# A change to a kernel

A Trainium2 kernel in Tile. Each change is traced through the code before it is run; then its result is given, and at the end why.

## The inputs

From the reference program:

~~~python
D_MODEL = 1024
BATCH = 1
SEQ = 512
DEPTH = 2
HEAD_DIM = 64
D_RNN = D_MODEL // 2
H_RNN = D_RNN // HEAD_DIM
RNN_BLOCK = D_RNN // H_RNN
CONV_W = 4
RG_C = 8.0
H_FOX = (D_MODEL // 2) // HEAD_DIM
FOX_W = H_FOX * HEAD_DIM
H_SB = D_MODEL // HEAD_DIM
SB_W = H_SB * HEAD_DIM
D_FF = 11 * D_MODEL // 4
Q_BLOCK = 128
RMS_EPS = 1e-6
N_EVEN = (DEPTH + 1) // 2
N_ODD = DEPTH // 2
HY_IN = 2 * D_RNN + 3 * FOX_W + H_FOX
HY_MIX = D_RNN + FOX_W
kernel_name = "hybrid_rglru_fox_stickbreak_macaron"
_drawn_inputs = setup_inputs
def setup_inputs(seed: int = 0) -> dict:
    key = jax.random.key(seed)
    ks = jax.random.split(key, 20)
    f32 = jnp.float32
    def nrm(k, shape, fan_in):
        return jax.random.normal(k, shape, f32) * (fan_in ** -0.5)
    a0 = jax.random.uniform(ks[9], (N_EVEN, D_RNN), f32, 0.9, 0.999)
    return {
        "x": jax.random.normal(ks[0], (BATCH, SEQ, D_MODEL), f32),
        "ffn_norm": 1.0 + 0.05 * jax.random.normal(ks[1], (DEPTH, 2, D_MODEL), f32),
        "ffn_w_in": nrm(ks[2], (DEPTH, 2, D_MODEL, 2 * D_FF), D_MODEL),
        "ffn_w_out": nrm(ks[3], (DEPTH, 2, D_FF, D_MODEL), D_FF),
        "mix_norm": 1.0 + 0.05 * jax.random.normal(ks[4], (DEPTH, D_MODEL), f32),
        "hy_w_in": nrm(ks[5], (N_EVEN, D_MODEL, HY_IN), D_MODEL),
        "rg_conv_w": nrm(ks[6], (N_EVEN, CONV_W, D_RNN), CONV_W),
        "rg_conv_b": 0.02 * jax.random.normal(ks[7], (N_EVEN, D_RNN), f32),
        "rg_gate_w": nrm(ks[8], (N_EVEN, 2, H_RNN, RNN_BLOCK, RNN_BLOCK), RNN_BLOCK),
        "rg_gate_b": 0.02 * jax.random.normal(ks[10], (N_EVEN, 2, D_RNN), f32),
        "rg_lambda": jnp.log(a0) - jnp.log1p(-a0),
        "fox_fgate_b": jax.random.uniform(ks[11], (N_EVEN, H_FOX), f32, 1.0, 4.0),
        "fox_qk_norm": 1.0 + 0.05 * jax.random.normal(ks[12], (N_EVEN, 2, HEAD_DIM), f32),
        "hy_w_out": nrm(ks[13], (N_EVEN, HY_MIX, D_MODEL), HY_MIX),
        "sb_w_qkv": nrm(ks[14], (N_ODD, D_MODEL, 3 * SB_W), D_MODEL),
        "sb_w_out": nrm(ks[15], (N_ODD, SB_W, D_MODEL), SB_W),
    }
def setup_inputs(seed=0):
    import zlib
    import numpy as np
    out = dict(_drawn_inputs(seed))
    spreads = {}
    factors = {'rg_conv_b': 2.729, 'rg_gate_b': 28.57, 'fox_qk_norm': 4.743}
    for name, (base, spread) in spreads.items():
        noise = np.random.default_rng([zlib.crc32(name.encode()), seed]).standard_normal(out[name].shape)
        drawn = base * np.exp(spread * noise) if base else spread * noise
        out[name] = __import__('jax').numpy.asarray(drawn.astype(out[name].dtype))
    for name, factor in factors.items():
        out[name] = (out[name] * factor).astype(out[name].dtype)
    return out
~~~

## The kernel

This version passes the check below.

~~~python
from contextlib import ExitStack
import numpy as np
import concourse.bass as bass
import concourse.tile as tile
from concourse import mybir
from concourse._compat import with_exitstack
from concourse.masks import make_identity
F32 = mybir.dt.float32
F32R = mybir.dt.float32r
AF = mybir.ActivationFunctionType
ALU = mybir.AluOpType
AX = mybir.AxisListType
P = 128
S = 512
D = 1024
KT = D // P
DFF = 2816
NF = DFF // P
NB = S // P
HD = 64
H_FOX = 8
H_SB = 16
EPS = 1e-6
NEG = -1.0e30
PSUM = bass.MemoryType.PSUM
G0 = 0
CW0 = 48
CB0 = 64
GB0 = 68
LA0 = 76
QK0 = 80
FB0 = 82
NPAR = 83
@with_exitstack
def kernel_body(ctx: ExitStack, tc: tile.TileContext, x, par, ffn_in, ffn_out,
                      hy_ug, hy_qkv, hy_f, rg_w, hy_out, sb_qk, sb_v, sb_out, out):
    nc = tc.nc
    V, A, G, T, SY = nc.vector, nc.scalar, nc.gpsimd, nc.tensor, nc.sync
    const = ctx.enter_context(tc.tile_pool(name="const", bufs=1))
    state = ctx.enter_context(tc.tile_pool(name="state", bufs=1))
    wp = ctx.enter_context(tc.tile_pool(name="wp", bufs=1))
    ps = ctx.enter_context(tc.tile_pool(name="ps", bufs=1, space=PSUM))
    def psum(tag, bufs):
        return ps.tile([P, S], F32, tag=tag, bufs=bufs, name=tag)
    def pmm():
        return psum("mm", 4)
    par_sb = const.tile([P, NPAR], F32, name="par_sb")
    SY.dma_start(out=par_sb, in_=par)
    def pcol(c):
        return par_sb[:, c:c + 1]
    ident = const.tile([P, P], F32, name="ident")
    make_identity(nc, ident)
    identr = const.tile([P, P], F32R, name="identr")
    V.tensor_copy(out=identr, in_=ident)
    mhalf = const.tile([P, 16], F32, name="mhalf")
    V.memset(mhalf, -0.5)
    ones = const.tile([P, 1], F32, name="ones")
    V.memset(ones, 1.0)
    zero = const.tile([P, 1], F32, name="zero")
    V.memset(zero, 0.0)
    mask_c = const.tile([P, P], F32R, name="mask_c")
    mask_s = const.tile([P, P], F32R, name="mask_s")
    xT = [state.tile([P, S], F32, name=f"x{k}") for k in range(KT)]
    xh = [None] * KT
    xl = [None] * KT
    def split(src, n, name, between=None):
        raw = wp.tile([P, D], F32, tag="raw", bufs=3, name="raw_" + name)
        hi = wp.tile([P, D], F32R, tag="hi", bufs=4, name="hi_" + name)
        lo = wp.tile([P, D], F32R, tag="lo", bufs=4, name="lo_" + name)
        step = n if between is None else n // len(between)
        for i, c in enumerate(range(0, n, step)):
            cs = slice(c, c + step)
            SY.dma_start(out=raw[:, cs], in_=src[:, cs])
            if between is not None:
                between[i]()
            A.copy(out=hi[:, cs], in_=raw[:, cs])
            V.tensor_tensor(out=lo[:, cs], in0=raw[:, cs], in1=hi[:, cs].bitcast(F32), op=ALU.subtract)
        return hi, lo
    def mm3(pt, pairs, start=True):
        n = len(pairs)
        for i, ((ah, al), (bh, bl)) in enumerate(pairs):
            T.matmul(out=pt, lhsT=ah, rhs=bh, start=(start and i == 0), stop=False)
            T.matmul(out=pt, lhsT=ah, rhs=bl, start=False, stop=False)
            T.matmul(out=pt, lhsT=al, rhs=bh, start=False, stop=(i == n - 1))
    def cols(w, k, c0=0, n=P, width=P):
        return tuple(t[:, k * width + c0:k * width + c0 + n] for t in w)
    acc = [None]
    def prep(k, g, first=False):
        sq = state.tile([P, S], F32, tag="sq", bufs=1, name="sq")
        if first:
            G.tensor_tensor(out=sq, in0=xT[k], in1=xT[k], op=ALU.mult)
        else:
            A.activation(out=sq, in_=xT[k], func=AF.Square)
        xh[k] = state.tile([P, S], F32R, tag=f"xh{k}", name=f"xh{k}")
        xl[k] = state.tile([P, S], F32R, tag=f"xl{k}", name=f"xl{k}")
        gc = pcol(G0 + g * KT + k)
        A.activation(out=xh[k], in_=xT[k], func=AF.Identity, scale=gc)
        V.scalar_tensor_tensor(out=xl[k], in0=xT[k], scalar=gc, in1=xh[k].bitcast(F32),
                               op0=ALU.mult, op1=ALU.subtract)
        if k == 0:
            acc[0] = state.tile([P, S], F32, tag="acc", bufs=1, name="acc")
            G.tensor_copy(out=acc[0], in_=sq)
        else:
            (V if first else G).tensor_tensor(out=acc[0], in0=acc[0], in1=sq, op=ALU.add)
    def rstd(need_bcast=True):
        pt = psum("t", 2)
        for tb in range(NB):
            T.matmul(out=pt[:, tb:tb + 1], lhsT=acc[0][:, tb * P:(tb + 1) * P], rhs=ones,
                     start=True, stop=True)
        rt = state.tile([P, NB], F32, tag="rt", bufs=2, name="rt")
        V.tensor_scalar(out=rt, in0=pt[:, :NB], scalar1=1.0 / D, scalar2=EPS, op0=ALU.mult, op1=ALU.add)
        G.tensor_tensor(out=rt, in0=rt, in1=mhalf[:, :NB], op=ALU.pow)
        pb = psum("t", 2)
        for tb in range(NB):
            T.transpose(out=pb[:, tb * P:(tb + 1) * P], in_=rt[:, tb:tb + 1].broadcast_to([P, P]),
                        identity=ident)
        rb = state.tile([P, S], F32, tag="rb", bufs=1, name="rb")
        A.copy(out=rb, in_=pb)
        return rt, rb
    def xp(k, sl=slice(None)):
        return (xh[k][:, sl], xl[k][:, sl])
    def proj(w, pt):
        mm3(pt, [(cols(w, k), xp(k)) for k in range(KT)])
    def ffn(f, g_next, last=False, between=None):
        with ExitStack() as es:
            gp = es.enter_context(tc.tile_pool(name=f"ffn{f}", bufs=1))
            gh, gl = [], []
            rb = None
            for j in range(NF):
                pa, pb = pmm(), pmm()
                proj(split(ffn_in[f, j, 0], D, "wa", between if j == 0 else None), pa)
                if j == 0:
                    _, rb = rstd()
                proj(split(ffn_in[f, j, 1], D, "wb"), pb)
                a = gp.tile([P, S], F32, tag="a", bufs=2, name="a")
                b = gp.tile([P, S], F32, tag="b", bufs=2, name="b")
                V.tensor_tensor(out=a, in0=pa, in1=rb, op=ALU.mult)
                A.activation(out=a, in_=a, func=AF.Silu)
                V.tensor_tensor(out=b, in0=pb, in1=rb, op=ALU.mult)
                V.tensor_tensor(out=b, in0=b, in1=a, op=ALU.mult)
                h = gp.tile([P, S], F32R, name=f"gh{j}")
                l = gp.tile([P, S], F32R, name=f"gl{j}")
                A.copy(out=h, in_=b)
                V.tensor_tensor(out=l, in0=b, in1=h.bitcast(F32), op=ALU.subtract)
                gh.append(h)
                gl.append(l)
                if f == 0 and j == 3:
                    channel_consts()
            for d in range(KT):
                po = pmm()
                pairs = []
                for c in range(0, NF, KT):
                    n = min(KT, NF - c)
                    w = split(ffn_out[f, d, :, c * P:(c + n) * P], n * P, "wo")
                    pairs += [(cols(w, k), (gh[c + k], gl[c + k])) for k in range(n)]
                mm3(po, pairs)
                V.scalar_tensor_tensor(out=xT[d], in0=po, scalar=0.5, in1=xT[d], op0=ALU.mult, op1=ALU.add)
                if last:
                    SY.dma_start(out=out[d], in_=xT[d])
                else:
                    prep(d, g_next)
    kap = const.tile([P, 4], F32, name="kap")
    gq = const.tile([P, 2], F32, name="gq")
    def channel_consts():
        t4 = [const.tile([P, 4], F32, name=f"t4{i}") for i in range(4)]
        la = par_sb[:, LA0:LA0 + 4]
        A.activation(out=t4[0], in_=la, func=AF.Abs)
        A.activation(out=t4[1], in_=t4[0], func=AF.Sigmoid)
        A.activation(out=kap, in_=t4[0], func=AF.Sigmoid, scale=-1.0)
        log1p_exp(t4[1], kap, t4[2], t4[3])
        V.tensor_scalar(out=t4[0], in0=la, scalar1=-1.0, scalar2=0.0, op0=ALU.mult, op1=ALU.max)
        V.tensor_tensor(out=kap, in0=kap, in1=t4[0], op=ALU.add)
        V.tensor_scalar(out=kap, in0=kap, scalar1=-4.0, scalar2=None, op0=ALU.mult)
        V.tensor_scalar(out=gq[:, 0:1], in0=pcol(QK0), scalar1=HD ** -0.5, scalar2=None, op0=ALU.mult)
        V.tensor_copy(out=gq[:, 1:2], in_=pcol(QK0 + 1))
    def log1p_exp(sp, sm, ww, pp):
        V.tensor_scalar(out=sp, in0=sp, scalar1=1.0, scalar2=None, op0=ALU.add)
        V.reciprocal(out=sp, in_=sp)
        V.tensor_tensor(out=sm, in0=sm, in1=sp, op=ALU.mult)
        V.tensor_tensor(out=ww, in0=sm, in1=sm, op=ALU.mult)
        V.tensor_scalar(out=pp, in0=ww, scalar1=1.0 / 17.0, scalar2=None, op0=ALU.mult)
        for q in range(15, 2, -2):
            V.scalar_tensor_tensor(out=pp, in0=pp, scalar=1.0 / q, in1=ww, op0=ALU.add, op1=ALU.mult)
        V.scalar_tensor_tensor(out=sm, in0=pp, scalar=1.0, in1=sm, op0=ALU.add, op1=ALU.mult)
        V.tensor_scalar(out=sm, in0=sm, scalar1=2.0, scalar2=None, op0=ALU.mult)
    def hybrid(g_next):
        with ExitStack() as es:
            mp = es.enter_context(tc.tile_pool(name="hy", bufs=1))
            def wk(name, dt=F32):
                return mp.tile([P, S + 4], dt, tag="wk", bufs=10, name=name)
            rt = rb = None
            y = []
            def y_tile():
                return tuple(mp.tile([P, S], F32R, tag="y", bufs=16, name="y") for _ in range(2))
            wg = []
            def gate_weights():
                raw = wp.tile([P, 2, 4, P], F32, tag="raw", bufs=3, name="wg_raw")
                G.memset(raw, 0.0)
                for hb in range(2):
                    sl = slice(hb * HD, (hb + 1) * HD)
                    SY.dma_start(out=raw[sl, :, :, sl], in_=rg_w[hb])
                wg.extend(mp.tile([P, 2, 4, P], F32R, tag=f"t{c}1", name=f"wg{c}") for c in "hl")
                A.copy(out=wg[0], in_=raw)
                V.tensor_tensor(out=wg[1], in0=raw, in1=wg[0].bitcast(F32), op=ALU.subtract)
            def rnn_in(i):
                nonlocal rt, rb
                pu = pmm()
                proj(split(hy_ug[i], D, "wu"), pu)
                if i == 0:
                    rt, rb = rstd()
                pg = pmm()
                proj(split(hy_ug[4 + i], D, "wgt"), pg)
                u = wk("u")
                G.memset(u[:, 0:3], 0.0)
                V.tensor_tensor(out=u[:, 3:3 + S], in0=pu, in1=rb, op=ALU.mult)
                gs = wk("gs")[:, :S]
                V.tensor_tensor(out=gs, in0=pg, in1=rb, op=ALU.mult)
                return u, gs
            def rnn_conv(i, u):
                xc = wk("xc")[:, :S]
                A.activation(out=xc, in_=u[:, 3:3 + S], func=AF.Identity, scale=pcol(CW0 + 4 * i + 3),
                             bias=pcol(CB0 + i))
                for j in range(3):
                    V.scalar_tensor_tensor(out=xc, in0=u[:, j:j + S], scalar=pcol(CW0 + 4 * i + j), in1=xc,
                                           op0=ALU.mult, op1=ALU.add)
                ch = wk("ch", F32R)[:, :S]
                cl = wk("cl", F32R)[:, :S]
                A.copy(out=ch, in_=xc)
                V.tensor_tensor(out=cl, in0=xc, in1=ch.bitcast(F32), op=ALU.subtract)
                return xc, ch, cl
            def rnn_gelu(gs):
                ge = wk("ge")[:, :S]
                A.activation(out=ge, in_=gs, func=AF.Square)
                V.tensor_scalar(out=ge, in0=ge, scalar1=0.044715, scalar2=1.0, op0=ALU.mult, op1=ALU.add)
                V.tensor_tensor(out=ge, in0=ge, in1=gs, op=ALU.mult)
                A.activation(out=ge, in_=ge, func=AF.Sigmoid, scale=2.0 * (2.0 / np.pi) ** 0.5)
                V.tensor_tensor(out=ge, in0=ge, in1=gs, op=ALU.mult)
                return ge
            def rnn_rec(i, xc, ch, cl, ge):
                pr, pi = pmm(), pmm()
                for g, pt in ((0, pr), (1, pi)):
                    mm3(pt, [((wg[0][:, g, i], wg[1][:, g, i]), (ch, cl))])
                r = wk("r")[:, :S]
                ig = wk("ig")[:, :S]
                A.activation(out=r, in_=pr, func=AF.Sigmoid, bias=pcol(GB0 + i))
                A.activation(out=ig, in_=pi, func=AF.Sigmoid, bias=pcol(GB0 + 4 + i))
                A.activation(out=r, in_=r, func=AF.Tanh, scale=kap[:, i:i + 1])
                V.tensor_tensor(out=ig, in0=ig, in1=xc, op=ALU.mult)
                rec = wk("rec")[:, :S]
                a = wk("dec")[:, :S]
                V.tensor_scalar(out=rec, in0=r, scalar1=-1.0, scalar2=1.0, op0=ALU.mult, op1=ALU.add)
                V.reciprocal(out=rec, in_=rec)
                V.scalar_tensor_tensor(out=a, in0=r, scalar=1.0, in1=rec, op0=ALU.add, op1=ALU.mult)
                A.activation(out=r, in_=r, func=AF.Sqrt, scale=-4.0)
                V.tensor_tensor(out=ig, in0=ig, in1=rec, op=ALU.mult)
                V.tensor_tensor(out=r, in0=r, in1=ig, op=ALU.mult)
                V.tensor_tensor_scan(out=rec, data0=a, data1=r, initial=0.0, op0=ALU.mult, op1=ALU.add)
                V.tensor_tensor(out=rec, in0=rec, in1=ge, op=ALU.mult)
                yh, yl = y_tile()
                A.copy(out=yh, in_=rec)
                V.tensor_tensor(out=yl, in0=rec, in1=yh.bitcast(F32), op=ALU.subtract)
                y.append((yh, yl))
            R2 = P
            ncs = mp.tile([R2, S], F32R, name="ncs")
            sel = mp.tile([R2, H_FOX], F32R, name="sel")
            msel = mp.tile([R2, H_FOX], F32R, name="msel")
            def forget():
                n = H_FOX
                w = split(hy_f, KT * n, "wf")
                pf = pmm()
                mm3(pf[:n], [(cols(w, k, 0, n, n), xp(k)) for k in range(KT)])
                xf = wk("xf")[:n, :S]
                V.tensor_tensor(out=xf, in0=pf[:n], in1=rb[:n], op=ALU.mult)
                A.activation(out=xf, in_=xf, func=AF.Identity, bias=par_sb[:n, FB0:FB0 + 1])
                pc = psum("t", 2)
                for tb in range(NB):
                    T.transpose(out=pc[:, tb * n:(tb + 1) * n], in_=xf[:, tb * P:(tb + 1) * P],
                                identity=ident[:n, :n])
                w5 = wk("f5")
                ft, sp, sm, ww, pp = (w5[:, 32 * q:32 * q + 32] for q in range(5))
                V.tensor_copy(out=ft, in_=pc[:, :NB * n])
                A.activation(out=sp, in_=ft, func=AF.Abs)
                A.activation(out=sm, in_=sp, func=AF.Sigmoid, scale=-1.0)
                A.activation(out=sp, in_=sp, func=AF.Sigmoid)
                log1p_exp(sp, sm, ww, pp)
                V.tensor_scalar(out=ft, in0=ft, scalar1=-1.0, scalar2=0.0, op0=ALU.mult, op1=ALU.max)
                nl = wk("nl")[:, :NB * R2].rearrange("p (b r) -> p b r", r=R2)
                G.memset(nl, 0.0)
                for o in (0, 32):
                    V.tensor_tensor(out=nl[:, :, o:o + n], in0=ft.rearrange("p (b r) -> p b r", r=n),
                                    in1=sm.rearrange("p (b r) -> p b r", r=n), op=ALU.add)
                pn = psum("t", 2)
                for tb in range(NB):
                    T.transpose(out=pn[:R2, tb * P:(tb + 1) * P], in_=nl[:, tb], identity=ident)
                nf = wk("nf")[:R2, :S]
                V.tensor_tensor_scan(out=nf, data0=ones[:R2].broadcast_to([R2, S]), data1=pn[:R2], initial=0.0,
                                     op0=ALU.mult, op1=ALU.add)
                A.copy(out=ncs, in_=nf)
                V.tensor_tensor(out=ncs[32:64], in0=nf[32:64], in1=ncs[32:64].bitcast(F32), op=ALU.subtract)
                G.memset(sel.bitcast(F32), 0.0)
                for o in (0, 32):
                    V.tensor_copy(out=sel[o:o + n], in_=ident[o:o + n, o:o + n])
                V.tensor_scalar(out=msel, in0=sel.bitcast(F32), scalar1=-1.0, scalar2=None, op0=ALU.mult)
            qT, kT, vv = {}, {}, {}
            def tok_proj(w, tb):
                pt = pmm()
                mm3(pt[:, :256], [(xp(k, slice(tb * P, (tb + 1) * P)), cols(w[k // 4], k % 4, 0, 256, 256))
                                  for k in range(KT)])
                return pt[:, :256]
            def heads(t):
                return t.rearrange("p (h e) -> p h e", e=HD)
            def qk_unit(half, which, dst):
                w = [split(hy_qkv[which, half, c], D, "wqk") for c in range(2)]
                ptr = [psum("t", 2) for _ in range(2)]
                for tb in range(NB):
                    pt = tok_proj(w, tb)
                    t = wk("q")
                    q, sq = t[:, :256], t[:, 256:512]
                    rc = rt[:, tb:tb + 1]
                    A.activation(out=sq, in_=pt, func=AF.Square, scale=rc)
                    ss = mp.tile([P, 4], F32, tag="ss", bufs=4, name="ss")
                    V.tensor_reduce(out=ss, in_=heads(sq), axis=AX.X, op=ALU.add)
                    V.tensor_scalar(out=ss, in0=ss, scalar1=1.0 / HD, scalar2=EPS, op0=ALU.mult, op1=ALU.add)
                    G.tensor_tensor(out=ss, in0=ss, in1=mhalf[:, :4], op=ALU.pow)
                    V.tensor_scalar(out=ss, in0=ss, scalar1=rc, scalar2=None, op0=ALU.mult)
                    V.tensor_tensor(out=heads(q), in0=heads(pt), in1=ss.unsqueeze(2).broadcast_to([P, 4, HD]),
                                    op=ALU.mult)
                    for pr in range(2):
                        T.transpose(out=ptr[pr][:, tb * P:(tb + 1) * P], in_=q[:, pr * P:(pr + 1) * P],
                                    identity=ident)
                for pr in range(2):
                    h = mp.tile([P, S], F32R, tag=f"{dst[0]}h", bufs=3, name="qkh")
                    l = mp.tile([P, S], F32R, tag=f"{dst[0]}l", bufs=3, name="qkl")
                    g = gq[:, which:which + 1]
                    A.activation(out=h, in_=ptr[pr], func=AF.Identity, scale=g)
                    V.scalar_tensor_tensor(out=l, in0=ptr[pr], scalar=g, in1=h.bitcast(F32),
                                           op0=ALU.mult, op1=ALU.subtract)
                    dst[1][2 * half + pr] = (h, l)
            def v_unit(half):
                w = [split(hy_qkv[2, half, c], D, "wv") for c in range(2)]
                for tb in range(NB):
                    pt = tok_proj(w, tb)
                    h = mp.tile([P, 256], F32R, name=f"vh{half}{tb}")
                    l = mp.tile([P, 256], F32R, name=f"vl{half}{tb}")
                    A.activation(out=h, in_=pt, func=AF.Identity, scale=rt[:, tb:tb + 1])
                    V.scalar_tensor_tensor(out=l, in0=pt, scalar=rt[:, tb:tb + 1], in1=h.bitcast(F32),
                                           op0=ALU.mult, op1=ALU.subtract)
                    vv[half, tb] = (h, l)
            def fox_pair(p):
                yp = y_tile()
                y.append(yp)
                for hb in range(2):
                    h = 2 * p + hb
                    hs = slice(hb * HD, (hb + 1) * HD)
                    def score(b, n):
                        sp = psum("s", 2)
                        bs = slice(b * P, n)
                        q, k = qT[p], kT[p]
                        T.matmul(out=sp[:, :n], lhsT=sel[:, h:h + 1].broadcast_to([R2, P]), rhs=ncs[:, :n],
                                 start=True, stop=False)
                        T.matmul(out=sp[:, :n], lhsT=ncs[:, bs], rhs=msel[:, h:h + 1].broadcast_to([R2, n]),
                                 start=False, stop=False)
                        T.matmul(out=sp[:, bs], lhsT=identr, rhs=mask_c, start=False, stop=False,
                                 skip_group_check=True)
                        mm3(sp[:, :n], [((q[0][hs, bs], q[1][hs, bs]), (k[0][hs, :n], k[1][hs, :n]))], False)
                        sc = wk("sc")[:, :n]
                        m = mp.tile([P, 2], F32, tag="m", bufs=4, name="m")
                        V.tensor_reduce(out=m[:, 0:1], in_=sp[:, :n], axis=AX.X, op=ALU.max, negate=True)
                        A.activation(out=sc, in_=sp[:, :n], func=AF.Exp, bias=m[:, 0:1], accum_out=m[:, 1:2])
                        V.reciprocal(out=m[:, 1:2], in_=m[:, 1:2])
                        A.activation(out=sc, in_=sc, func=AF.Identity, scale=m[:, 1:2])
                        return sc
                    weigh(mp, score, lambda kb: tuple(t[:, (p % 2) * P:(p % 2 + 1) * P] for t in vv[p // 2, kb]),
                          yp, hs)
            def out_proj(c, fin):
                for dq in range(4):
                    w = split(hy_out[c, dq], D, "who")
                    for dd in range(2):
                        d = 2 * dq + dd
                        po = pmm()
                        mm3(po, [(cols(w, k, dd * P, P, 256), y[4 * c + k]) for k in range(4)])
                        V.tensor_tensor(out=xT[d], in0=po, in1=xT[d], op=ALU.add)
                        if fin:
                            prep(d, g_next)
            st = {}
            def r_in(i):
                st[i] = rnn_in(i)
            def r_conv(i):
                u, gs = st[i]
                st[i] = rnn_conv(i, u) + (rnn_gelu(gs),)
            def r_rec(i):
                rnn_rec(i, *st.pop(i))
            r_in(0)
            forget()
            gate_weights()
            r_conv(0)
            r_in(1)
            r_rec(0)
            r_conv(1)
            r_in(2)
            r_rec(1)
            r_conv(2)
            r_in(3)
            r_rec(2)
            r_conv(3)
            qk_unit(0, 0, ("q", qT))
            r_rec(3)
            qk_unit(0, 1, ("k", kT))
            v_unit(0)
            fox_pair(0)
            qk_unit(1, 0, ("q", qT))
            qk_unit(1, 1, ("k", kT))
            fox_pair(1)
            v_unit(1)
            fox_pair(2)
            fox_pair(3)
            out_proj(0, False)
            out_proj(1, True)
    def weigh(mp, score, v_of, yp, hs, pt_bufs=1):
        po = pmm()
        for half in range(2):
            nk = 2 * half + 2
            th = mp.tile([P, nk, 256], F32R, tag=f"th{half}", bufs=pt_bufs, name="th")
            tl = mp.tile([P, nk, 256], F32R, tag=f"tl{half}", bufs=pt_bufs, name="tl")
            for b in (2 * half, 2 * half + 1):
                n = (b + 1) * P
                w = score(b, n)
                pt = psum("t", 2)
                for kb in range(b + 1):
                    T.transpose(out=pt[:, kb * P:(kb + 1) * P], in_=w[:, kb * P:(kb + 1) * P], identity=ident)
                cs = slice((b % 2) * P, (b % 2 + 1) * P)
                ptv = pt.rearrange("p (k q) -> p k q", q=P)[:, :b + 1]
                A.copy(out=th[:, :b + 1, cs], in_=ptv)
                V.tensor_tensor(out=tl[:, :b + 1, cs], in0=ptv, in1=th[:, :b + 1, cs].bitcast(F32),
                                op=ALU.subtract)
            q0 = half * 256
            n_mm = 3 * nk
            i = 0
            for kb in range(nk):
                vh, vl = v_of(kb)
                o = P if kb == nk - 1 else 0
                for l, r in ((vh, th), (vh, tl), (vl, th)):
                    T.matmul(out=po[:, q0 + o:q0 + 256], lhsT=l, rhs=r[:, kb, o:], start=(i == 0),
                             stop=(i == n_mm - 1), skip_group_check=True)
                    i += 1
        A.copy(out=yp[0][hs], in_=po[hs])
        V.tensor_tensor(out=yp[1][hs], in0=po[hs], in1=yp[0][hs].bitcast(F32), op=ALU.subtract)
    def stick(g_next):
        with ExitStack() as es:
            mp = es.enter_context(tc.tile_pool(name="sb", bufs=1))
            def wk(name, dt=F32):
                return mp.tile([P, S + 4], dt, tag="wk", bufs=11, name=name)
            y = []
            rt = rb = None
            rs = mp.tile([P, 2, NB], F32, name="rs")
            qk = {}
            vv = {}
            def qk_tile(p):
                nonlocal rt, rb
                for j in range(2):
                    pt = pmm()
                    proj(split(sb_qk[p, j], D, "wqk"), pt)
                    if rb is None:
                        rt, rb = rstd()
                        V.tensor_scalar(out=rs[:, 0], in0=rt, scalar1=HD ** -0.5, scalar2=None, op0=ALU.mult)
                        V.tensor_scalar(out=rs[:, 1], in0=rt, scalar1=-HD ** -0.5, scalar2=None, op0=ALU.mult)
                    h = mp.tile([P, S], F32R, tag=f"qk{j}h", bufs=2, name="qkh")
                    l = mp.tile([P, S], F32R, tag=f"qk{j}l", bufs=2, name="qkl")
                    t = pt
                    if j == 1:
                        t = wk("qk")[:, :S]
                        V.tensor_tensor(out=t, in0=pt, in1=rb, op=ALU.mult)
                    A.copy(out=h, in_=t)
                    V.tensor_tensor(out=l, in0=t, in1=h.bitcast(F32), op=ALU.subtract)
                    qk[p, j] = (h, l)
            def v_unit(q):
                w = [split(sb_v[q, c], D, "wv") for c in range(2)]
                for tb in range(NB):
                    pt = pmm()
                    mm3(pt[:, :256], [(xp(k, slice(tb * P, (tb + 1) * P)), cols(w[k // 4], k % 4, 0, 256, 256))
                                      for k in range(KT)])
                    h = mp.tile([P, 256], F32R, tag=f"vh{tb}", bufs=2, name="vh")
                    l = mp.tile([P, 256], F32R, tag=f"vl{tb}", bufs=2, name="vl")
                    A.activation(out=h, in_=pt[:, :256], func=AF.Identity, scale=rt[:, tb:tb + 1])
                    V.scalar_tensor_tensor(out=l, in0=pt[:, :256], scalar=rt[:, tb:tb + 1], in1=h.bitcast(F32),
                                           op0=ALU.mult, op1=ALU.subtract)
                    vv[q, tb] = (h, l)
            def sb_pair(p):
                yp = tuple(mp.tile([P, S], F32R, name=f"y{p}{c}") for c in "hl")
                y.append(yp)
                for hb in range(2):
                    hs = slice(hb * HD, (hb + 1) * HD)
                    def score(b, n):
                        sp = psum("s", 2)
                        bs = slice(b * P, n)
                        q, k = qk[p, 0], qk[p, 1]
                        mm3(sp[:, :n], [((q[0][hs, bs], q[1][hs, bs]), (k[0][hs, :n], k[1][hs, :n]))])
                        T.matmul(out=sp[:, bs], lhsT=identr, rhs=mask_s, start=False, stop=True,
                                 skip_group_check=True)
                        be = wk("be")[:, :n]
                        nb = wk("nb")[:, :n]
                        c = wk("c")
                        A.activation(out=nb, in_=sp[:, :n], func=AF.Sigmoid, scale=rs[:, 1, b:b + 1])
                        A.activation(out=be, in_=sp[:, :n], func=AF.Sigmoid, scale=rs[:, 0, b:b + 1])
                        G.memset(c[:, n:n + 1], 1.0)
                        V.tensor_tensor_scan(out=c[:, 0:n][:, ::-1], data0=nb[:, ::-1],
                                             data1=zero.broadcast_to([P, n]), initial=1.0,
                                             op0=ALU.mult, op1=ALU.add)
                        V.tensor_tensor(out=be, in0=be, in1=c[:, 1:n + 1], op=ALU.mult)
                        return be
                    weigh(mp, score, lambda kb: tuple(t[:, (p % 2) * P:(p % 2 + 1) * P] for t in vv[p // 2, kb]),
                          yp, hs)
            qk_tile(0)
            v_unit(0)
            for p in range(8):
                if p < 7:
                    qk_tile(p + 1)
                if p % 2 == 0 and p < 6:
                    v_unit(p // 2 + 1)
                sb_pair(p)
            for d in range(KT):
                w = split(sb_out[d], D, "wso")
                po = pmm()
                mm3(po, [(cols(w, k), y[k]) for k in range(KT)])
                V.tensor_tensor(out=xT[d], in0=po, in1=xT[d], op=ALU.add)
                prep(d, g_next)
    def load_x(k0):
        def go():
            for k in (k0, k0 + 1):
                SY.dma_start(out=xT[k], in_=x[k])
                prep(k, 0, first=True)
        return go
    for m, op in ((mask_c, ALU.is_ge), (mask_s, ALU.is_gt)):
        mf = state.tile([P, S], F32, tag="sq", bufs=1, name="mf")[:, :P]
        G.memset(mf, 0.0)
        G.affine_select(out=mf, in_=mf, pattern=[[-1, P]], compare_op=op, fill=NEG, base=0, channel_multiplier=1)
        V.tensor_copy(out=m, in_=mf)
    ffn(0, 4, between=[load_x(k) for k in range(0, KT, 2)])
    hybrid(1)
    ffn(1, 2)
    ffn(2, 5)
    stick(3)
    ffn(3, None, last=True)
def _layout(i):
    c = np.ascontiguousarray
    x = c(i["x"][0].T).reshape(KT, P, S)
    par = np.zeros((P, NPAR), np.float32)
    norms = [i["ffn_norm"][0, 0], i["ffn_norm"][0, 1], i["ffn_norm"][1, 0], i["ffn_norm"][1, 1],
             i["mix_norm"][0], i["mix_norm"][1]]
    for n, g in enumerate(norms):
        par[:, G0 + n * KT:G0 + (n + 1) * KT] = g.reshape(KT, P).T
    par[:, CW0:CW0 + 16] = i["rg_conv_w"][0].reshape(4, 4, P).transpose(2, 1, 0).reshape(P, 16)
    par[:, CB0:CB0 + 4] = i["rg_conv_b"][0].reshape(4, P).T
    par[:, GB0:GB0 + 8] = i["rg_gate_b"][0].reshape(8, P).T
    par[:, LA0:LA0 + 4] = i["rg_lambda"][0].reshape(4, P).T
    qk = i["fox_qk_norm"][0]
    par[:, QK0:QK0 + 2] = np.concatenate([qk, qk], axis=1).T
    par[:H_FOX, FB0] = i["fox_fgate_b"][0]
    w = i["ffn_w_in"].reshape(4, KT, P, 2, NF, P)
    ffn_in = c(w.transpose(0, 4, 3, 2, 1, 5)).reshape(4, NF, 2, P, D)
    w = i["ffn_w_out"].reshape(4, NF, P, KT, P)
    ffn_out = c(w.transpose(0, 3, 2, 1, 4)).reshape(4, KT, P, DFF)
    w = i["hy_w_in"][0]
    hy_ug = c(w[:, :1024].reshape(KT, P, 8, P).transpose(2, 1, 0, 3)).reshape(8, P, D)
    hy_qkv = c(w[:, 1024:2560].reshape(2, 4, P, 3, 2, 256).transpose(3, 4, 0, 2, 1, 5)).reshape(3, 2, 2, P, D)
    hy_f = c(w[:, 2560:].reshape(KT, P, H_FOX).transpose(1, 0, 2)).reshape(P, KT * H_FOX)
    rg_w = c(i["rg_gate_w"][0].reshape(2, 4, 2, HD, HD).transpose(2, 3, 0, 1, 4))
    hy_out = c(i["hy_w_out"][0].reshape(2, 4, P, 4, 256).transpose(0, 3, 2, 1, 4)).reshape(2, 4, P, D)
    w = i["sb_w_qkv"][0]
    sb_qk = c(w[:, :2048].reshape(KT, P, 2, 8, P).transpose(3, 2, 1, 0, 4)).reshape(8, 2, P, D)
    sb_v = c(w[:, 2048:].reshape(2, 4, P, 4, 256).transpose(3, 0, 2, 1, 4)).reshape(4, 2, P, D)
    sb_out = c(i["sb_w_out"][0].reshape(KT, P, KT, P).transpose(2, 1, 0, 3)).reshape(KT, P, D)
    return [x, par, ffn_in, ffn_out, hy_ug, hy_qkv, hy_f, rg_w, hy_out, sb_qk, sb_v, sb_out]
def kernel(**inputs):
    import concourse.bacc as _bacc
    from concourse.bass_utils import run_bass_kernel_spmd as _run
    nc = _bacc.Bacc("TRN2", target_bir_lowering=False, num_devices=1)
    arrays, args = {}, []
    for n, a in enumerate(_layout({k: np.asarray(v) for k, v in inputs.items()})):
        arrays[f"in_{n}_dram"] = a
        args.append(nc.dram_tensor(f"in_{n}_dram", a.shape, mybir.dt.from_np(a.dtype), kind="ExternalInput").ap())
    args.append(nc.dram_tensor("out_0_dram", (KT, P, S), F32, kind="ExternalOutput").ap())
    with tile.TileContext(nc, schedule_with_timeline_sim=True) as tc:
        kernel_body(tc, *args)
    r = _run(nc, [arrays], core_ids=[0])
    got = r.results[0]["out_0_dram"]
    return np.ascontiguousarray(got.reshape(D, S).T).reshape(1, S, D)
~~~

## The check

Each version is built for the chip and then run in the instruction-level simulator with its race detector on. The run must end, and the outputs must be finite and agree with the reference within bounds. A version can fail by a data race, a semaphore race, a deadlock, NaN or inf, wrong values, a read of memory that it has not written, or a refusal by the build. The simulator fills memory that was never written with NaN and refuses most reads of bytes that still belong to an earlier tile. Tile gives a tile its slot at its first write; tiles of one tag take their slots in the order in which the code first writes them, while other ready work may be reordered; a deadlock over slots is found when the kernel is built.

## Change 1, to the kernel above

~~~diff
--- before.py
+++ after.py
@@ -160,6 +160,10 @@
                 else:
                     prep(d, g_next)
     kap = const.tile([P, 4], F32, name="kap")
+    hkap = const.tile([P, 4], F32, name="hkap")
+    hgb = const.tile([P, 8], F32, name="hgb")
+    half = const.tile([P, 1], F32, name="half")
+    V.memset(half, 0.5)
     gq = const.tile([P, 2], F32, name="gq")
     def channel_consts():
         t4 = [const.tile([P, 4], F32, name=f"t4{i}") for i in range(4)]
@@ -171,6 +175,8 @@
         V.tensor_scalar(out=t4[0], in0=la, scalar1=-1.0, scalar2=0.0, op0=ALU.mult, op1=ALU.max)
         V.tensor_tensor(out=kap, in0=kap, in1=t4[0], op=ALU.add)
         V.tensor_scalar(out=kap, in0=kap, scalar1=-4.0, scalar2=None, op0=ALU.mult)
+        V.tensor_scalar(out=hkap, in0=kap, scalar1=0.5, scalar2=None, op0=ALU.mult)
+        V.tensor_scalar(out=hgb, in0=par_sb[:, GB0:GB0 + 8], scalar1=0.5, scalar2=None, op0=ALU.mult)
         V.tensor_scalar(out=gq[:, 0:1], in0=pcol(QK0), scalar1=HD ** -0.5, scalar2=None, op0=ALU.mult)
         V.tensor_copy(out=gq[:, 1:2], in_=pcol(QK0 + 1))
     def log1p_exp(sp, sm, ww, pp):
@@ -189,7 +195,6 @@
             def wk(name, dt=F32):
                 return mp.tile([P, S + 4], dt, tag="wk", bufs=10, name=name)
             rt = rb = None
-            y = []
             def y_tile():
                 return tuple(mp.tile([P, S], F32R, tag="y", bufs=16, name="y") for _ in range(2))
             wg = []
@@ -231,35 +236,39 @@
             def rnn_gelu(gs):
                 ge = wk("ge")[:, :S]
                 A.activation(out=ge, in_=gs, func=AF.Square)
-                V.tensor_scalar(out=ge, in0=ge, scalar1=0.044715, scalar2=1.0, op0=ALU.mult, op1=ALU.add)
+                A.activation(out=ge, in_=ge, func=AF.Identity, scale=0.044715, bias=ones)
                 V.tensor_tensor(out=ge, in0=ge, in1=gs, op=ALU.mult)
-                A.activation(out=ge, in_=ge, func=AF.Sigmoid, scale=2.0 * (2.0 / np.pi) ** 0.5)
-                V.tensor_tensor(out=ge, in0=ge, in1=gs, op=ALU.mult)
+                A.activation(out=ge, in_=ge, func=AF.Tanh, scale=(2.0 / np.pi) ** 0.5)
+                V.scalar_tensor_tensor(out=ge, in0=ge, scalar=1.0, in1=gs, op0=ALU.add, op1=ALU.mult)
                 return ge
             def rnn_rec(i, xc, ch, cl, ge):
                 pr, pi = pmm(), pmm()
                 for g, pt in ((0, pr), (1, pi)):
                     mm3(pt, [((wg[0][:, g, i], wg[1][:, g, i]), (ch, cl))])
-                r = wk("r")[:, :S]
+                t = wk("t")[:, :S]
                 ig = wk("ig")[:, :S]
-                A.activation(out=r, in_=pr, func=AF.Sigmoid, bias=pcol(GB0 + i))
-                A.activation(out=ig, in_=pi, func=AF.Sigmoid, bias=pcol(GB0 + 4 + i))
-                A.activation(out=r, in_=r, func=AF.Tanh, scale=kap[:, i:i + 1])
-                V.tensor_tensor(out=ig, in0=ig, in1=xc, op=ALU.mult)
-                rec = wk("rec")[:, :S]
-                a = wk("dec")[:, :S]
-                V.tensor_scalar(out=rec, in0=r, scalar1=-1.0, scalar2=1.0, op0=ALU.mult, op1=ALU.add)
-                V.reciprocal(out=rec, in_=rec)
-                V.scalar_tensor_tensor(out=a, in0=r, scalar=1.0, in1=rec, op0=ALU.add, op1=ALU.mult)
-                A.activation(out=r, in_=r, func=AF.Sqrt, scale=-4.0)
-                V.tensor_tensor(out=ig, in0=ig, in1=rec, op=ALU.mult)
-                V.tensor_tensor(out=r, in0=r, in1=ig, op=ALU.mult)
-                V.tensor_tensor_scan(out=rec, data0=a, data1=r, initial=0.0, op0=ALU.mult, op1=ALU.add)
-                V.tensor_tensor(out=rec, in0=rec, in1=ge, op=ALU.mult)
+                b = wk("b")[:, :S]
+                o = wk("o")[:, :S]
+                kc, hc = kap[:, i:i + 1], hkap[:, i:i + 1]
+                A.activation(out=o, in_=pr, func=AF.Tanh, bias=hgb[:, i:i + 1], scale=0.5)
+                A.activation(out=ig, in_=pi, func=AF.Tanh, bias=hgb[:, 4 + i:5 + i], scale=0.5)
+                A.activation(out=t, in_=o, func=AF.Tanh, scale=hc, bias=hc)
+                A.activation(out=b, in_=o, func=AF.Exp, scale=kc, bias=kc)
+                V.scalar_tensor_tensor(out=ig, in0=ig, scalar=1.0, in1=xc, op0=ALU.add, op1=ALU.mult)
+                A.activation(out=b, in_=b, func=AF.Identity, bias=ones)
+                A.activation(out=o, in_=t, func=AF.Identity, scale=-0.5, bias=half)
+                V.tensor_tensor(out=o, in0=o, in1=b, op=ALU.mult)
+                V.scalar_tensor_tensor(out=b, in0=o, scalar=2.0, in1=b, op0=ALU.subtract, op1=ALU.mult)
+                V.tensor_scalar(out=o, in0=b, scalar1=-1.0, scalar2=-1.0, op0=ALU.mult, op1=ALU.add)
+                A.activation(out=t, in_=t, func=AF.Sqrt, scale=-1.0 / 16.0)
+                V.scalar_tensor_tensor(out=ig, in0=ig, scalar=-1.0, in1=b, op0=ALU.mult, op1=ALU.mult)
+                V.tensor_tensor(out=t, in0=t, in1=ig, op=ALU.mult)
+                V.tensor_tensor_scan(out=b, data0=o, data1=t, initial=0.0, op0=ALU.mult, op1=ALU.add)
+                V.tensor_tensor(out=b, in0=b, in1=ge, op=ALU.mult)
                 yh, yl = y_tile()
-                A.copy(out=yh, in_=rec)
-                V.tensor_tensor(out=yl, in0=rec, in1=yh.bitcast(F32), op=ALU.subtract)
-                y.append((yh, yl))
+                A.copy(out=yh, in_=b)
+                V.tensor_tensor(out=yl, in0=b, in1=yh.bitcast(F32), op=ALU.subtract)
+                return yh, yl
             R2 = P
             ncs = mp.tile([R2, S], F32R, name="ncs")
             sel = mp.tile([R2, H_FOX], F32R, name="sel")
@@ -347,8 +356,7 @@
                                            op0=ALU.mult, op1=ALU.subtract)
                     vv[half, tb] = (h, l)
             def fox_pair(p):
-                yp = y_tile()
-                y.append(yp)
+                yp = y_fox[p] = y_tile()
                 for hb in range(2):
                     h = 2 * p + hb
                     hs = slice(hb * HD, (hb + 1) * HD)
@@ -372,50 +380,49 @@
                         return sc
                     weigh(mp, score, lambda kb: tuple(t[:, (p % 2) * P:(p % 2 + 1) * P] for t in vv[p // 2, kb]),
                           yp, hs)
-            def out_proj(c, fin):
+            def out_proj(c, y, fin):
                 for dq in range(4):
                     w = split(hy_out[c, dq], D, "who")
                     for dd in range(2):
                         d = 2 * dq + dd
                         po = pmm()
-                        mm3(po, [(cols(w, k, dd * P, P, 256), y[4 * c + k]) for k in range(4)])
+                        mm3(po, [(cols(w, k, dd * P, P, 256), y[k]) for k in range(4)])
                         V.tensor_tensor(out=xT[d], in0=po, in1=xT[d], op=ALU.add)
                         if fin:
                             prep(d, g_next)
             st = {}
-            def r_in(i):
-                st[i] = rnn_in(i)
             def r_conv(i):
                 u, gs = st[i]
                 st[i] = rnn_conv(i, u) + (rnn_gelu(gs),)
             def r_rec(i):
-                rnn_rec(i, *st.pop(i))
-            r_in(0)
+                y_rnn[i] = rnn_rec(i, *st.pop(i))
+            y_rnn, y_fox = {}, {}
+            st[0] = rnn_in(0)
             forget()
             gate_weights()
+            qk_unit(0, 0, ("q", qT))
             r_conv(0)
-            r_in(1)
+            qk_unit(0, 1, ("k", kT))
             r_rec(0)
+            v_unit(0)
+            st[1] = rnn_in(1)
+            fox_pair(0)
             r_conv(1)
-            r_in(2)
+            qk_unit(1, 0, ("q", qT))
             r_rec(1)
-            r_conv(2)
-            r_in(3)
-            r_rec(2)
-            r_conv(3)
-            qk_unit(0, 0, ("q", qT))
-            r_rec(3)
-            qk_unit(0, 1, ("k", kT))
-            v_unit(0)
-            fox_pair(0)
-            qk_unit(1, 0, ("q", qT))
             qk_unit(1, 1, ("k", kT))
             fox_pair(1)
+            st[2] = rnn_in(2)
             v_unit(1)
+            r_conv(2)
+            r_rec(2)
             fox_pair(2)
+            st[3] = rnn_in(3)
+            r_conv(3)
+            r_rec(3)
             fox_pair(3)
-            out_proj(0, False)
-            out_proj(1, True)
+            out_proj(0, y_rnn, False)
+            out_proj(1, y_fox, True)
     def weigh(mp, score, v_of, yp, hs, pt_bufs=1):
         po = pmm()
         for half in range(2):
~~~

### Trace

1. The diff, hunk by hunk.
 - Consts: `hkap` [P,4], `hgb` [P,8] and `half` [P,1] join the `const` pool; `half` is set to 0.5.
 - `channel_consts`: two Vector writes fill `hkap` and `hgb`.
 - `hybrid`: the list `y` goes away.
 - `rnn_gelu`: Identity with `bias=ones`, then Tanh, then an add-and-multiply.
 - `rnn_rec`: four `wk` tiles `t, ig, b, o` replace `r, ig, rec, dec`; new formulas; it returns `yh, yl`.
 - `fox_pair`: stores into `y_fox[p]`. `out_proj` takes a dict.
 - Schedule: the recurrent units are interleaved with `qk_unit`, `v_unit` and `fox_pair`. Among the tags involved are `wk` (10), `y` (16), PSUM `mm` (4), `t` (2), `s` (2), and `th*`/`tl*` (1 each).

2. New constants. Who writes them before a read? `half` is written by `V.memset(half, 0.5)`. `hkap` and `hgb` are written in `channel_consts()`, which runs at `f == 0 and j == 3`, ahead of `hybrid(1)`. `hkap` reads `kap` after its last rewrite by -4.0. The columns GB0..GB0+7 of `par_sb` come from the parameter load. Does the name `half` get shadowed inside `rnn_rec`? `qk_unit(half, ...)`, `v_unit(half)` and the loop in `weigh` bind their own locals, so `rnn_rec` sees the tile. Closed. The per-partition bias operands are [P,1] fp32 in SBUF, a form the Trainium skill gives for ACTIVATE.

3. Gelu. The old code gave gs·sigmoid(2cu); the new one gives (1+tanh(cu))·gs, which is twice that. The factor 2 must be repaid in the recurrence.

4. Recurrence. With o = tanh(z/2), the gate is (1+o)/2, so `scale=hc, bias=hc` gives t = tanh(kap·gate), as before. `scale=kc, bias=kc` gives E = exp(2·kap·gate). Then b = 1+E, and o = 0.5-0.5t = 1/(1+E). The product o·b is about 1, and `(o - 2)·b` is about -(1+E), a Newton-style correction. `o = -b - 1` gives E, which equals the old (1+t)/(1-t). The input term is sqrt(-t)/4 · 2·sig·xc·(1+E) = sqrt(-t)·sig·xc·(1+E)/2; the old one was 2·sqrt(-t)·sig·xc·(1+E)/2. The new value is half of the old. The scan is linear, so its output is halved, and the doubled `ge` restores it. The values agree.

5. `y` storage. Four recurrent pairs and four fox pairs make 16 tiles in 16 slots, so none is reused. `out_proj(0, y_rnn, False)` reads keys 0..3 filled by `r_rec`; `out_proj(1, y_fox, True)` reads keys filled by `fox_pair`. `y_rnn, y_fox = {}, {}` precedes every call. Closed.

6. Gate weights. `wg.extend(mp.tile([P, 2, 4, P], F32R, tag=f"t{c}1", name=f"wg{c}") for c in "hl")` makes tags `th1` and `tl1` in pool `hy`, whose `bufs=1`. `weigh` takes `tag=f"th{half}", bufs=pt_bufs` from the same `mp`, with `pt_bufs=1`; for half 1 that is `th1` and `tl1`. So `wg[0]` and the half-1 `th` share one slot, likewise `wg[1]` and `tl`. Both shapes are 4096 bytes per partition, so the sharing is deliberate. Does the new order respect it? Before the change, `r_rec(3)` preceded `fox_pair(0)` in the code, so every `wg` reader came first. Now `fox_pair(0)` precedes `r_rec(1)`, `r_rec(2)` and `r_rec(3)`, and each of them reads `wg[0][:, g, i], wg[1][:, g, i]`. A tile's release depends on all its accessors, so `wg` frees `th1` only after the matmuls of `r_rec(3)`.

7. Could those matmuls simply be scheduled ahead, so that `fox_pair(0)` merely waits? Follow head `hb=0` of `fox_pair(0)`.
 - Half 0: b=0 and b=1 write `th0`/`tl0` and release their `pt` tiles; `po` is written.
 - Half 1, b=2: the transposes write a `pt` of tag `t`. Its reader `A.copy(out=th[:, :b + 1, cs], in_=ptv)` is the first write of `th1` and waits for `wg`. This `pt` stays held.
 - b=3: a second `pt` is filled and its copy waits for the same tile. Both slots of `t` are now held.
 - `hb=1`, b=0: its `pt` is a third `t` tile and gets no slot. Its `th0` is therefore never filled, and the `po` of `hb=1` is never first written.

8. Does `r_rec(1)` need anything behind that? `rnn_rec` begins with `pr, pi = pmm(), pmm()`, tag `mm`. Tiles of one tag are first written in code order, and `pr` of unit 1 comes after the `po` of `fox_pair(0)`, `hb=1`, and after the `pt`s of `qk_unit(1, 0)`. Neither can be written, so `pr` cannot be either. For unit 3 there is also `rnn_in(3)`, whose `pu` and `pg` are later `mm` tiles.

9. The cycle is: `wg` release → `r_rec(1..3)` matmuls → `mm` order → `po` of `hb=1` → `th0` of `hb=1` → a `t` slot → the copy into `th1` of `hb=0` → `wg` release. Can a reordering of ready work break it? The `mm` order and the two `t` slots are fixed by tag, and neither copy can run without the `th1` slot. If b=3 were slower to take its slot, it would still precede `hb=1` in the tag's order. No other supplier of the slot exists, since `bufs=1`.

10. Remaining places. The live `wk` tiles at `fox_pair(0)` are `u, gs` of unit 1 plus the score tiles, within ten; `r_rec(0)` holds `xc, ch, cl, ge, t, ig, b, o`, eight, with `q` tiles transient. Neither is the obstacle. Both `qk` tag sets have 3 slots, for at most three live pairs of each: pairs 0 and 1, then 2 and 3, with pair 0 released by `fox_pair(0)`.

11. Forecast. The arithmetic and constants hold. The one fault is that `th1`/`tl1` are wanted by attention while the gate weights in them still have three readers later in the code, and those readers are queued by tag order behind the attention. It does not depend on timing, and the build's slot allocation should find it, before any race or stale read could occur. A deadlock is expected.

Verdict before the run: it deadlocks (chance of passing: 3 in 100).

### Result

The version deadlocked.

~~~text
DeadlockException: Deadlock detected!
Tile hi_wu_4069 (needed by I-4072, InstTensorCopy from kernel.py::76) is waiting for a slot of tag 'hi' of pool 'wp' (bufs=4); all of that tag's slots are held by hi_wqk_3513, hi_wqk_3519, hi_wqk_3706, hi_wqk_3712.
Tile raw_wv_4140 (needed by I-4143, InstDMACopy from kernel.py::73) is waiting for a slot of tag 'raw' of pool 'wp' (bufs=3); all of that tag's slots are held by raw_wgt_4099, raw_wu_4068, raw_wv_4134.
Tile th_3343 (needed by I-3362, InstTensorCopy from kernel.py::440) is waiting for a slot of tag 'th1' of pool 'hy' (bufs=1); all of that tag's slots are held by wgh_2728.
Tile t_3414 (needed by I-3415, InstMatmult from kernel.py::437) is waiting for a slot of tag 't' (without tag= or offset=, a tile's tag is its name) of pool 'ps' (bufs=2); all of that tag's slots are held by t_3358, t_3377.
Tile s_3915 (needed by I-3916, InstMatmult from kernel.py::367) is waiting for a slot of tag 's' (without tag= or offset=, a tile's tag is its name) of pool 'ps' (bufs=2); all of that tag's slots are held by s_3872, s_3889.
If the tiles on a line above must be live at the same time, raise bufs= for their tag or give some of them another tag.
  line 590, in kernel: with tile.TileContext(nc, schedule_with_timeline_sim=True) as tc:
~~~

## Trying a fix

Steps 6 to 9 already found this fault: `th_3343` waits for `th1`, held by `wgh_2728`, while `t_3358` and `t_3377` fill tag `t`. The gate weights need slots attention does not claim; four `y` tiles cost no space, and their readers end before the seventeenth `y`-tag tile.

~~~diff
--- before.py
+++ after.py
@@ -205,7 +205,10 @@
                     sl = slice(hb * HD, (hb + 1) * HD)
                     SY.dma_start(out=raw[sl, :, :, sl], in_=rg_w[hb])
-                wg.extend(mp.tile([P, 2, 4, P], F32R, tag=f"t{c}1", name=f"wg{c}") for c in "hl")
-                A.copy(out=wg[0], in_=raw)
-                V.tensor_tensor(out=wg[1], in0=raw, in1=wg[0].bitcast(F32), op=ALU.subtract)
+                for g in range(2):
+                    h = mp.tile([P, 4, P], F32R, tag="y", bufs=16, name="wgh")
+                    l = mp.tile([P, 4, P], F32R, tag="y", bufs=16, name="wgl")
+                    A.copy(out=h, in_=raw[:, g])
+                    V.tensor_tensor(out=l, in0=raw[:, g], in1=h.bitcast(F32), op=ALU.subtract)
+                    wg.append((h, l))
             def rnn_in(i):
                 nonlocal rt, rb
@@ -245,5 +248,5 @@
                 pr, pi = pmm(), pmm()
                 for g, pt in ((0, pr), (1, pi)):
-                    mm3(pt, [((wg[0][:, g, i], wg[1][:, g, i]), (ch, cl))])
+                    mm3(pt, [((wg[g][0][:, i], wg[g][1][:, i]), (ch, cl))])
                 t = wk("t")[:, :S]
                 ig = wk("ig")[:, :S]
~~~

Four weight tiles and twelve output tiles fill the 16 `y` slots through `fox_pair(2)`. The matmuls of `r_rec(3)` then free four slots, just enough for its own pair and for `fox_pair(3)`. Each tile has 2048 bytes per partition, so the pool does not grow. In code order no more than eight `wk`, three of each `qk` tag and two `t` tiles are live. The remaining risk is a numerical bound that the deadlock hid, judged small. Chance of passing: 90 in 100.

The patched version passed the check.

The run confirms that gate weights in `y` slots let the new order build and stay within bounds; the patched version was not run on a chip. The patch cures the fault and keeps the change. It gives up a separate `y` slot for every output tile: the pairs of `r_rec(3)` and `fox_pair(3)` now reuse slots that the weights release. Contrary to the try's wording, attention does claim `y` slots, since `fox_pair` takes its outputs from them; the sharing is safe because the last matmuls that read the weights, in `r_rec(3)`, come before the first tile that reuses one of their slots.

## Why change 1 failed

The rule, from Tile's slot scheme: a slot frees only after the last access to its tile, so sharing a tag of one slot, like `th1` here, is safe only where no such access is queued behind the next owner's work. In the passing kernel `r_rec(3)` stood before `fox_pair(0)`, so every matmul that reads `wg` came ahead of the attention tiles.

On a chip. The build stops while the instructions are being ordered, so no program exists and nothing reaches a chip.

The trace in hindsight. Steps 6 to 9 decided it. The message confirms the links through `th1` and `t`. Step 9's link through `mm` is not named there; the message shows waits on `hi`, `raw` and `s` instead, so the message alone does not show how the cycle closes behind the wait on `t`.

The patched version keeps the change's arithmetic, and its outputs agree within the check's bounds. Step 5's count of 16 held for the change; the patch adds four weight tiles to that tag, so reuse now begins with the pair of `r_rec(3)`.

To carry over. When a change reorders phases, list every tag that tiles of different phases share, and find the tile that takes over each earlier tile's slot. In straight code it is enough that the earlier tile's last access, read or write, comes before that tile's first write in code order; where it comes later, check that it does not wait, through data, slots or the order of a tag, for work behind that write.
